# Order of the GpSimd stream in the modulation phase: streaming the row weights against modulating the context tokens

A Trainium2 kernel in raw Bass, reviewed for correctness before it was run.

## The reference

~~~python
import jax, jax.numpy as jnp
from jax import lax
import numpy as np
D_MODEL = 2048
BATCH = 1
SEQ = 256
DEPTH = 1
GRID_W = 64
CTX_LEN = 256
D_MIX = D_MODEL
HEAD_DIM = 128
D_ATTN = D_MIX // 2
N_Q_HEADS = D_ATTN // HEAD_DIM
N_KV_HEADS = 2
Q_PER_KV = N_Q_HEADS // N_KV_HEADS
D_KV = N_KV_HEADS * HEAD_DIM
WINDOW = 128
BLOCK = 128
D_GMLP = D_MIX // 4
N_GMLP_HEADS = D_GMLP // HEAD_DIM
GMLP_CHUNK = 128
D_CONV = D_MIX - D_ATTN - D_GMLP
CONV_WIDTH = 31
Q_END = D_ATTN
K_END = Q_END + D_KV
V_END = K_END + D_KV
G_END = V_END + 2 * D_GMLP
D_IN = G_END + 2 * D_CONV
N_EXPERTS = 16
N_EXPERT_GROUPS = 4
EXPERTS_PER_GROUP = N_EXPERTS // N_EXPERT_GROUPS
TOP_K = 2
D_EXPERT = 1024
ROPE_THETA = 10000.0
EPS = 1e-6
NEG_INF = -1e30
kernel_name = 'hybrid_parallel_heads_dit_block'
def rmsnorm(x, g):
    xf = x.astype(jnp.float32)
    y = xf * lax.rsqrt(jnp.mean(xf * xf, axis=-1, keepdims=True) + EPS)
    return (y * g.astype(jnp.float32)).astype(x.dtype)
def layernorm(x, g, b):
    xf = x.astype(jnp.float32)
    mu = jnp.mean(xf, axis=-1, keepdims=True)
    xc = xf - mu
    var = jnp.mean(xc * xc, axis=-1, keepdims=True)
    y = xc * lax.rsqrt(var + EPS) * g.astype(jnp.float32) + b.astype(jnp.float32)
    return y.astype(x.dtype)
def modulate(x, shift, scale):
    return x * (1 + scale) + shift
def axial_rope_tables(n_tokens):
    rows = n_tokens // GRID_W
    row = jnp.repeat(jnp.arange(rows, dtype=jnp.float32), GRID_W)
    col = jnp.tile(jnp.arange(GRID_W, dtype=jnp.float32), rows)
    n_freq = HEAD_DIM // 4
    inv_freq = ROPE_THETA ** (-jnp.arange(n_freq, dtype=jnp.float32) / n_freq)
    ang = jnp.concatenate([row[:, None] * inv_freq, col[:, None] * inv_freq], axis=-1)
    return jnp.cos(ang)[None, :, None, :], jnp.sin(ang)[None, :, None, :]
def apply_rope(x, cos, sin):
    cos = cos.astype(x.dtype)
    sin = sin.astype(x.dtype)
    x1, x2 = x[..., :HEAD_DIM // 2], x[..., HEAD_DIM // 2:]
    return jnp.concatenate([x1 * cos - x2 * sin, x1 * sin + x2 * cos], axis=-1)
def split_heads(z, n_heads):
    return z.reshape(z.shape[0], z.shape[1], n_heads, HEAD_DIM)
def kv_heads(z_kv, k_g):
    k = rmsnorm(split_heads(z_kv[..., :D_KV], N_KV_HEADS), k_g)
    v = split_heads(z_kv[..., D_KV:], N_KV_HEADS)
    return k, v
def window_attention(q, k, v, k_c, v_c, sink):
    B, S = q.shape[0], q.shape[1]
    nb = S // BLOCK
    scale = HEAD_DIM ** -0.5
    qb = q.reshape(B, nb, BLOCK, N_KV_HEADS, Q_PER_KV, HEAD_DIM)
    pad = ((0, 0), (BLOCK, BLOCK), (0, 0), (0, 0))
    kp = jnp.pad(k, pad).reshape(B, nb + 2, BLOCK, N_KV_HEADS, HEAD_DIM)
    vp = jnp.pad(v, pad).reshape(B, nb + 2, BLOCK, N_KV_HEADS, HEAD_DIM)
    kb = jnp.concatenate([kp[:, :-2], kp[:, 1:-1], kp[:, 2:]], axis=2)
    vb = jnp.concatenate([vp[:, :-2], vp[:, 1:-1], vp[:, 2:]], axis=2)
    s_loc = jnp.einsum('bnqhgd,bnkhd->bhgnqk', qb, kb).astype(jnp.float32) * scale
    qpos = jnp.arange(nb)[:, None] * BLOCK + jnp.arange(BLOCK)[None, :]
    kpos = (jnp.arange(nb)[:, None] - 1) * BLOCK + jnp.arange(3 * BLOCK)[None, :]
    valid = ((jnp.abs(kpos[:, None, :] - qpos[:, :, None]) <= WINDOW)
             & (kpos[:, None, :] >= 0) & (kpos[:, None, :] < S))
    s_loc = jnp.where(valid, s_loc, NEG_INF)
    s_ctx = jnp.einsum('bnqhgd,blhd->bhgnql', qb, k_c).astype(jnp.float32) * scale
    s_sink = jnp.broadcast_to(sink.astype(jnp.float32).reshape(N_KV_HEADS, Q_PER_KV)[None, :, :, None, None, None],
                              s_loc.shape[:-1] + (1,))
    p = jax.nn.softmax(jnp.concatenate([s_loc, s_ctx, s_sink], axis=-1), axis=-1)
    n_loc = 3 * BLOCK
    n_ctx = k_c.shape[1]
    p_loc = p[..., :n_loc].astype(v.dtype)
    p_ctx = p[..., n_loc:n_loc + n_ctx].astype(v.dtype)
    o = (jnp.einsum('bhgnqk,bnkhd->bnqhgd', p_loc, vb)
         + jnp.einsum('bhgnql,blhd->bnqhgd', p_ctx, v_c))
    return o.reshape(B, S, N_Q_HEADS * HEAD_DIM)
def context_attention(q_c, k_c, v_c, sink):
    B, L = q_c.shape[0], q_c.shape[1]
    scale = HEAD_DIM ** -0.5
    qg = q_c.reshape(B, L, N_KV_HEADS, Q_PER_KV, HEAD_DIM)
    s = jnp.einsum('blhgd,bmhd->bhglm', qg, k_c).astype(jnp.float32) * scale
    s_sink = jnp.broadcast_to(sink.astype(jnp.float32).reshape(N_KV_HEADS, Q_PER_KV)[None, :, :, None, None],
                              s.shape[:-1] + (1,))
    p = jax.nn.softmax(jnp.concatenate([s, s_sink], axis=-1), axis=-1)
    o = jnp.einsum('bhglm,bmhd->blhgd', p[..., :L].astype(v_c.dtype), v_c)
    return o.reshape(B, L, N_Q_HEADS * HEAD_DIM)
def chunk_gmlp(z, ln_g, ln_b, w_s, b_s):
    B, T = z.shape[0], z.shape[1]
    z = jax.nn.gelu(z)
    u, v = z[..., :D_GMLP], z[..., D_GMLP:]
    v = layernorm(v, ln_g, ln_b)
    vc = v.reshape(B, T // GMLP_CHUNK, GMLP_CHUNK, N_GMLP_HEADS, HEAD_DIM)
    mixed = jnp.einsum('hpq,bnqhd->bnphd', w_s, vc) + b_s.T[:, :, None]
    return u * mixed.reshape(B, T, D_GMLP)
def conformer_conv(z, w_dw, b_dw, ln_g, ln_b):
    a, g = z[..., :D_CONV], z[..., D_CONV:]
    y = a * jax.nn.sigmoid(g)
    y = lax.conv_general_dilated(y, w_dw[:, None, :].astype(y.dtype), window_strides=(1,),
                                 padding=((CONV_WIDTH // 2, CONV_WIDTH // 2),),
                                 dimension_numbers=('NWC', 'WIO', 'NWC'),
                                 feature_group_count=D_CONV) + b_dw
    return jax.nn.silu(layernorm(y, ln_g, ln_b))
def grouped_moe(x, w_router, router_bias, w_gate, w_up, w_down):
    B, T = x.shape[0], x.shape[1]
    scores = jax.nn.sigmoid((x @ w_router).astype(jnp.float32))
    sel = scores + router_bias.astype(jnp.float32)
    grp = sel.reshape(B, T, N_EXPERT_GROUPS, EXPERTS_PER_GROUP)
    grp_score = lax.top_k(grp, 2)[0].sum(axis=-1)
    gmask = jax.nn.one_hot(jnp.argmax(grp_score, axis=-1), N_EXPERT_GROUPS, dtype=jnp.bool_)
    masked = jnp.where(jnp.repeat(gmask, EXPERTS_PER_GROUP, axis=-1), sel, NEG_INF)
    _, idx = lax.top_k(masked, TOP_K)
    chosen = jnp.take_along_axis(scores, idx, axis=-1)
    gates = chosen / jnp.sum(chosen, axis=-1, keepdims=True)
    combine = jnp.einsum('btk,btke->bte', gates, jax.nn.one_hot(idx, N_EXPERTS, dtype=jnp.float32)).astype(x.dtype)
    y = jnp.zeros_like(x)
    for e in range(N_EXPERTS):
        h = jax.nn.silu(x @ w_gate[e]) * (x @ w_up[e])
        y = y + combine[..., e:e + 1] * (h @ w_down[e])
    return y
def setup_inputs(seed: int = 0) -> dict:
    key = jax.random.key(seed)
    ks = jax.random.split(key, 26)
    f32 = jnp.float32
    D = D_MODEL
    def nrm(k, shape, s):
        return jax.random.normal(k, shape, f32) * s
    return {
        'x': nrm(ks[0], (BATCH, SEQ, D), 1.0),
        'c': nrm(ks[1], (BATCH, D), 1.0),
        'ctx': nrm(ks[2], (BATCH, CTX_LEN, D), 1.0),
        'c_ctx': nrm(ks[3], (D,), 1.0),
        'w_mod': nrm(ks[4], (DEPTH, D, 6 * D), 0.5 * D ** -0.5),
        'b_mod': nrm(ks[5], (DEPTH, 6 * D), 0.02),
        'norm_mix_g': 1.0 + nrm(ks[6], (DEPTH, D), 0.02),
        'norm_ffn_g': 1.0 + nrm(ks[7], (DEPTH, D), 0.02),
        'w_in': nrm(ks[8], (DEPTH, D, D_IN), D ** -0.5),
        'w_out': nrm(ks[9], (DEPTH, D_MIX, D), D_MIX ** -0.5),
        'q_norm_g': 1.0 + nrm(ks[10], (DEPTH, HEAD_DIM), 0.02),
        'k_norm_g': 1.0 + nrm(ks[11], (DEPTH, HEAD_DIM), 0.02),
        'attn_sink': nrm(ks[12], (DEPTH, N_Q_HEADS), 0.5),
        'gmlp_ln_g': 1.0 + nrm(ks[13], (DEPTH, D_GMLP), 0.02),
        'gmlp_ln_b': nrm(ks[14], (DEPTH, D_GMLP), 0.02),
        'gmlp_w_s': nrm(ks[15], (DEPTH, N_GMLP_HEADS, GMLP_CHUNK, GMLP_CHUNK), GMLP_CHUNK ** -0.5),
        'gmlp_b_s': 1.0 + nrm(ks[16], (DEPTH, N_GMLP_HEADS, GMLP_CHUNK), 0.02),
        'conv_w': nrm(ks[17], (DEPTH, CONV_WIDTH, D_CONV), CONV_WIDTH ** -0.5),
        'conv_b': nrm(ks[18], (DEPTH, D_CONV), 0.02),
        'conv_ln_g': 1.0 + nrm(ks[19], (DEPTH, D_CONV), 0.02),
        'conv_ln_b': nrm(ks[20], (DEPTH, D_CONV), 0.02),
        'w_router': nrm(ks[21], (D, N_EXPERTS), D ** -0.5),
        'router_bias': nrm(ks[22], (N_EXPERTS,), 0.01),
        'w_gate': nrm(ks[23], (DEPTH, N_EXPERTS, D, D_EXPERT), D ** -0.5),
        'w_up': nrm(ks[24], (DEPTH, N_EXPERTS, D, D_EXPERT), D ** -0.5),
        'w_down': nrm(ks[25], (DEPTH, N_EXPERTS, D_EXPERT, D), D_EXPERT ** -0.5),
    }
def reference(x, c, ctx, c_ctx, w_mod, b_mod, norm_mix_g, norm_ffn_g, w_in, w_out, q_norm_g, k_norm_g,
              attn_sink, gmlp_ln_g, gmlp_ln_b, gmlp_w_s, gmlp_b_s, conv_w, conv_b, conv_ln_g, conv_ln_b,
              w_router, router_bias, w_gate, w_up, w_down):
    L = ctx.shape[1]
    cos, sin = axial_rope_tables(x.shape[1])
    silu_c = jax.nn.silu(c)
    silu_cc = jax.nn.silu(c_ctx)
    h_l, h_c = x, ctx
    for layer in range(DEPTH):
        last = layer == DEPTH - 1
        w_in_l = w_in[layer]
        mod_l = jnp.split((silu_c @ w_mod[layer] + b_mod[layer])[:, None, :], 6, axis=-1)
        mod_c = jnp.split(silu_cc @ w_mod[layer] + b_mod[layer], 6, axis=-1)
        n_l = modulate(rmsnorm(h_l, norm_mix_g[layer]), mod_l[0], mod_l[1])
        n_c = modulate(rmsnorm(h_c, norm_mix_g[layer]), mod_c[0], mod_c[1])
        z_l = n_l @ w_in_l
        if last:
            z_c = n_c @ w_in_l[:, Q_END:V_END]
            kv_c = z_c
        else:
            z_c = n_c @ w_in_l
            kv_c = z_c[..., Q_END:V_END]
        k_c, v_c = kv_heads(kv_c, k_norm_g[layer])
        q_l = apply_rope(rmsnorm(split_heads(z_l[..., :Q_END], N_Q_HEADS), q_norm_g[layer]), cos, sin)
        k_l, v_l = kv_heads(z_l[..., Q_END:V_END], k_norm_g[layer])
        k_l = apply_rope(k_l, cos, sin)
        attn_l = window_attention(q_l, k_l, v_l, k_c, v_c, attn_sink[layer])
        gm_l = chunk_gmlp(z_l[..., V_END:G_END], gmlp_ln_g[layer], gmlp_ln_b[layer], gmlp_w_s[layer], gmlp_b_s[layer])
        cv_l = conformer_conv(z_l[..., G_END:], conv_w[layer], conv_b[layer], conv_ln_g[layer], conv_ln_b[layer])
        out_l = jnp.concatenate([attn_l, gm_l, cv_l], axis=-1) @ w_out[layer]
        if not last:
            q_c = rmsnorm(split_heads(z_c[..., :Q_END], N_Q_HEADS), q_norm_g[layer])
            attn_c = context_attention(q_c, k_c, v_c, attn_sink[layer])
            gm_c = chunk_gmlp(z_c[..., V_END:G_END], gmlp_ln_g[layer], gmlp_ln_b[layer], gmlp_w_s[layer], gmlp_b_s[layer])
            cv_c = conformer_conv(z_c[..., G_END:], conv_w[layer], conv_b[layer], conv_ln_g[layer], conv_ln_b[layer])
            out_c = jnp.concatenate([attn_c, gm_c, cv_c], axis=-1) @ w_out[layer]
            h_c = h_c + mod_c[2] * out_c
        h_l = h_l + mod_l[2] * out_l
        m_l = modulate(rmsnorm(h_l, norm_ffn_g[layer]), mod_l[3], mod_l[4])
        if last:
            h_l = h_l + mod_l[5] * grouped_moe(m_l, w_router, router_bias, w_gate[layer], w_up[layer], w_down[layer])
        else:
            m_c = modulate(rmsnorm(h_c, norm_ffn_g[layer]), mod_c[3], mod_c[4])
            y = grouped_moe(jnp.concatenate([m_c, m_l], axis=1), w_router, router_bias,
                            w_gate[layer], w_up[layer], w_down[layer])
            h_c = h_c + mod_c[5] * y[:, :L]
            h_l = h_l + mod_l[5] * y[:, L:]
    return h_l
_drawn_inputs = setup_inputs
def setup_inputs(seed=0):
    import zlib
    import numpy as np
    out = dict(_drawn_inputs(seed))
    spreads = {}
    factors = {'norm_mix_g': 5.218,
     'q_norm_g': 24.207,
     'k_norm_g': 25.789,
     'attn_sink': 8.0,
     'gmlp_ln_g': 33.024,
     'gmlp_ln_b': 34.322,
     'gmlp_b_s': 32.171,
     'conv_b': 64.0,
     'conv_ln_g': 200.0,
     'conv_ln_b': 64.0,
     'norm_ffn_g': 8.0,
     'router_bias': 7.804}
    for name, (base, spread) in spreads.items():
        noise = np.random.default_rng([zlib.crc32(name.encode()), seed]).standard_normal(out[name].shape)
        drawn = base * np.exp(spread * noise) if base else spread * noise
        out[name] = __import__('jax').numpy.asarray(drawn.astype(out[name].dtype))
    for name, factor in factors.items():
        out[name] = (out[name] * factor).astype(out[name].dtype)
    return out
~~~

## The kernel before

This version deadlocked:

~~~text
DeadlockException: Deadlock detected!
simulate(): machine quiescent with 19 timeline(s) still parked — deadlock:
  core 0 I-118: parked on SemWait { wait: SyncWait { sync_type: semaphore, id: 140, ant_name: Some("slot_free"), wait_mode: sem_ge_imm, wait_value: Some(32), wait_reg: None }, receive_overhead_ns: 0 }
  core 0 I-392: parked on SemWait { wait: SyncWait { sync_type: semaphore, id: 149, ant_name: Some("ctxT_saved"), wait_mode: sem_ge_imm, wait_value: Some(4), wait_reg: None }, receive_overhead_ns: 35 }
  core 0 I-393: parked on DeviceAcquire { device: Engine { engine: Pool, component: WAIT_STAGE }, role: OTHER, parts: DeviceParts { mask: 65535, mode: 0 } }
  core 0 I-394: parked on DeviceAcquire { device: Engine { engine: Pool, component: WAIT_STAGE }, role: OTHER, parts: DeviceParts { mask: 65535, mode: 0 } }
  core 0 I-395: parked on DeviceAcquire { device: Engine { engine: Pool, component: WAIT_STAGE }, role: OTHER, parts: DeviceParts { mask: 65535, mode: 0 } }
  core 0 I-397: parked on DeviceAcquire { device: Engine { engine: Pool, component: WAIT_STAGE }, role: OTHER, parts: DeviceParts { mask: 65535, mode: 0 } }
  core 0 I-399: parked on DeviceAcquire { device: Engine { engine: Pool, component: WAIT_STAGE }, role: OTHER, parts: DeviceParts { mask: 65535, mode: 0 } }
  core 0 I-5007: parked on SemWait { wait: SyncWait { sync_type: semaphore, id: 148, ant_name: Some("ctxT_done"), wait_mode: sem_ge_imm, wait_value: Some(3), wait_reg: None }, receive_overhead_ns: 8 }
[cut]
~~~

Parts that the change does not touch are left out, as marked.

~~~python
from contextlib import ExitStack
import numpy as np
import concourse.bass as bass
from concourse import mybir
F32 = mybir.dt.float32
I32 = mybir.dt.int32
ALU = mybir.AluOpType
ACT = mybir.ActivationFunctionType
AX = mybir.AxisListType
P = 128
D = 2048
KT = D // P
SEQ = 256
TT = SEQ // P
HD = 128
NH, NKV = 8, 2
GRID_W = 64
CW = 31
PAD = CW // 2
NE, NG, EPG = 16, 4, 4
FE = 1024
EPS = 1e-6
BIG = 1e30
N = 512
SLOTS = 8
PRE_SLOTS = 6
HALF = D // 2
HALF_SLOTS = 4
CH = 2048
BASE, REST = 32, 64
BLK = BASE + REST
NBLK = -(-SEQ // BLK)
CAND = NBLK * NE
JOBS = NE + (2 * SEQ - NE) // BLK + 1
NUMBERS = 3 * JOBS
JCH = 24
FIRST_SUMS = (0, 2, 2, 3)
OUT_PIECES = [(0, 0, 1024), (0, 1024, 2048), (1, 0, 1024), (1, 1024, 1536), (1, 1536, 2048)]
JPAIR = JCH // 2
FIRST_EXPERT = NE - 1
GROUPS = [("a", 2560), ("g", 3072), ("q0", 0), ("kv", 1024), ("q1", 512), ("v", 2048), ("u", 1536)]
# ... lines 42 to 95 left out
SCHEDULE = make_schedule()
CHUNK_STEPS = [s for s in SCHEDULE if s[0] in ("mod", "wout", "gate") or (s[0] == "win" and s[2] % 4 == 0)]
NPRE = len(CHUNK_STEPS)
NUMBER = {s: n for n, s in enumerate(CHUNK_STEPS)}
def constants():
# ... lines 101 to 105 left out
    col = np.tile(np.arange(GRID_W, dtype=f), rows)
# ... lines 107 to 142 left out
PARAM_COLS = [("c", 32), ("gains", 32), ("b_s", 4), ("cv_g", 4), ("cv_b", 4), ("b_mix", 32),
              ("conv", 4 * (CW + 1)), ("w_sT", 4 * P), ("qk_gain", 2 * HD), ("sink", NH), ("rbias", NE),
              ("gm_gb", 2 * N), ("wr", KT * NE)]
PARAM_AT, PARAMS = {}, 0
# ... lines 147 to 149 left out
FIRST_PARAMS = PARAM_AT["conv"][0]
CONST_AT, ALL_COLS, _ = constants()
CONST_COLS = CONST_AT["cos"][0]
def build(nc, x, ctx, params, consts, b_half, b_gate, w_mix, w_half, w_gmod, w_in, w_out, w_gate, w_up, w_down, out):
    with ExitStack() as stack:
        def sb(name, shape, dt=F32):
            return stack.enter_context(nc.sbuf_tensor(name, shape, dt))
        def sem(name):
            return stack.enter_context(nc.semaphore(name))
# ... lines 159 to 206 left out
        nT = nT_all[:, 0:KT * 2 * SEQ].rearrange("p (k t) -> p k t", k=KT)
        hrT = nT_all[:, TT * D:2 * TT * D].rearrange("p (k t) -> p k t", k=KT)
        def part(buf, at, n):
            return buf[:, at:at + n]
        oh_rows, oh_second = probs[:, :, 0:BLK], probs[:, :, BLK:2 * BLK]
        spare, spare2 = early[:, 1, :], once[:, 0:CH]
        xg = part(spare, 0, KT * BLK).rearrange("p (k s) -> p k s", k=KT)
        xg_second = part(big, TT * D, KT * BLK).rearrange("p (k s) -> p k s", k=KT)
        spread_T = [part(spare, 1536 + 256 * i, 256).rearrange("p (t n) -> p t n", t=TT) for i in range(2)]
        outs = [part(spare2, 0, N), part(spare2, N, 2 * N).rearrange("p (h n) -> p h n", h=2)]
        hT = [part(spare2, 3 * N, 256), part(bufA, 0, 512)]
        silu_g = [part(bufA, 512, 256), part(work, 0, 512)]
        hidden = [part(bufA, 768, 256), part(work, 512, 512)]
        oh_out = [part(bufB, 256 * i, 256).rearrange("p (t s) -> p t s", t=TT) for i in range(2)]
        bc = work[:, 0:3 * SEQ].rearrange("p (i t) -> p i t", i=3)
        rt = heads[:, 0:24 * TT * NE].rearrange("p (i t e) -> p i t e", i=24, t=TT)
        yT_flat = yT[:].rearrange("p c t -> p (c t)")
        probsT = yT_flat[:, 0:4 * SEQ].rearrange("p (k t) -> p k t", k=4)
        cand = yT_flat[:, 0:4 * CAND].rearrange("p (t i c) -> p t i c", t=TT, i=2)
        candT = yT_flat[0:CAND, 256:768].rearrange("c (t i p) -> c t i p", t=TT, i=2)
        job = yT_flat[:, 768:768 + 4 * JOBS].rearrange("p (i t j) -> p i t j", i=2, t=TT)
        qT = early[:, 0, :].rearrange("p (h t) -> p h t", h=NH)
        kT = early[:, 1, 0:1024].rearrange("p (h t) -> p h t", h=NKV)
        vtok = early[:, 1, 1024:2048].rearrange("p (t n) -> p t n", t=2 * TT)
        gate_b = early[:, 0, :]
        gate_out = [early[:, 0, 0:N], early[:, 0, N:3 * N].rearrange("p (h n) -> p h n", h=2)]
        MORE = 2 * TT * D + TT * D + P
        job_pairs = [ring[:, i:i + 2, :].rearrange("p s n -> p (s n)") for i in (6, 0, 2, 4)]
        job_pairs += [big[:, MORE:MORE + 2 * CH], late[:, 0:2 * CH]]
        job_pairs += [nT_all[:, 0:2 * CH], big[:, TT * D:2 * TT * D], once[:]]
        total = nT_all[:, 0:TT * D].rearrange("p (t d) -> p t d", t=TT)
        first_pairs = (0, 1, 8, 2, 3, 6, 7, 4, 5, 0, 1, 2)
        next_pairs = (3, 4, 5, 0, 1, 2, 3, 4, 5, 0, 1, 2)
        acc = bufB[:].rearrange("p (c t) -> p c t", c=4)
        aT = bufA[:].rearrange("p (c t) -> p c t", c=4)
        vbuf = bufA[:].rearrange("p (t n) -> p t n", t=TT)
        ubuf = bufB[:].rearrange("p (t n) -> p t n", t=TT)
        mix_g, ffn_g = par("gains")[:, 0:16], par("gains")[:, 16:32]
        b_s, cv_g, cv_b = par("b_s"), par("cv_g"), par("cv_b")
        b_mix = par("b_mix").rearrange("p (s k) -> p s k", s=2)
        half_slots = ring[:, PRE_SLOTS:SLOTS, :].rearrange("p s (h n) -> p (s h) n", h=2)
        ps = stack.enter_context(nc.psum_tensor("ps", [P, 8, N], F32))
        Z = [ps[:, i, :] for i in range(4)]
        S = [ps[:, 4, :], ps[:, 5, :]]
        C = [ps[:, 2, :], ps[:, 3, :]]
        T, M = ps[:, 6, :], ps[:, 7, :]
        Gb, Ub, Db = [ps[:, 1, 0:256], ps[:, 0, :]], [ps[:, 3, 0:256], ps[:, 2, :]], [ps[:, 0, :], ps[:, 2:4, :]]
        spreads = ps[:, 3, :].rearrange("p (i n) -> p i n", i=2)
        Yb = ps[:, 4:8, :]
        pair = {A_: 0, G_: 2, Q0_: 4, KV_: 0, Q1_: 4, V_: 0, U_: 4}
        par_in, const_in, table_in, tok_in, ctx_in, rest_in, misc_in = (sem(s) for s in (
            "par_in", "const_in", "table_in", "tok_in", "ctx_in", "rest_in", "misc_in"))
        half_in = [sem(f"half_in{i}") for i in range(HALF_SLOTS)]
        bias_in, half_zero = sem("bias_in"), sem("half_zero")
        half_step, half_done, half_saved = sem("half_step"), sem("half_done"), sem("half_saved")
        shift_done = sem("shift_done")
        gate_bias_in, gate_saved = sem("gate_bias_in"), sem("gate_saved")
        first_ready, first_saved = sem("first_ready"), sem("first_saved")
        half_scaled = sem("half_scaled")
        half_free = sem("half_free")
        landed = [sem(f"landed{i}") for i in range(SLOTS)]
        job_landed = [sem(f"job_landed{i}") for i in range(len(job_pairs))]
        slot_free = sem("slot_free")
        zeroed = sem("zeroed")
        silu_done = sem("silu_done")
        sumsq_done, scaled, tokT_done = sem("sumsq_done"), sem("scaled"), sem("tokT_done")
        tokT_act, tokT_dve = sem("tokT_act"), sem("tokT_dve")
        ctxT_done, ctxT_saved = sem("ctxT_done"), sem("ctxT_saved")
        row_done, row_saved, ext_done, modcol_saved = (sem(s) for s in (
            "row_done", "row_saved", "ext_done", "modcol_saved"))
        scale_done, nT_ready, nC_ready = sem("scale_done"), sem("nT_ready"), sem("nC_ready")
        a_saved, g_saved, conv_done = (sem(s) for s in ("a_saved", "g_saved", "conv_done"))
        csum_done, centred, csq_saved, csq_done, cnorm = (sem(s) for s in (
            "csum_done", "centred", "csq_saved", "csq_done", "cnorm"))
        conv_saved, csq_read = sem("conv_saved"), sem("csq_read")
        sq_saved, qk_read, v_saved, rope_done, headT_done, headT_saved = (sem(s) for s in (
            "sq_saved", "qk_read", "v_saved", "rope_done", "headT_done", "headT_saved"))
        score_done, neg_max, exp_done, den_done, probs_done, pT_done, pT0_saved, pT1_saved, pv_done, pv_saved = (
            sem(s) for s in ("score_done", "neg_max", "exp_done", "den_done", "probs_done", "pT_done",
                             "pT0_saved", "pT1_saved", "pv_done", "pv_saved"))
        gelu_v, v_ready, spatial_done, mixed_saved, gelu_u, gated, gatedT_done, gatedT_saved = (
            sem(s) for s in ("gelu_v", "v_ready", "spatial_done", "mixed_saved", "gelu_u", "gated",
                             "gatedT_done", "gatedT_saved"))
        bcast_done, bcast_saved = sem("bcast_done"), sem("bcast_saved")
        h_ready, hT_done, hT_saved, hsq_done, wr_ready = (sem(s) for s in (
            "h_ready", "hT_done", "hT_saved", "hsq_done", "wr_ready"))
        logit_done, logit_saved, score_saved, rbias_row, mask_ready, pos_done, cand_ready, candT_done = (
            sem(s) for s in ("logit_done", "logit_saved", "score_saved", "rbias_row", "mask_ready",
                             "pos_done", "cand_ready", "candT_done"))
        count_saved, order_done, table_oh, table_done, table_ready = (sem(s) for s in (
            "count_saved", "order_done", "table_oh", "table_done", "table_ready"))
        oh_ready, gathered, next_gathered, xg_ready, silu_saved, hidden_ready, total_ready = (sem(s) for s in (
            "oh_ready", "gathered", "next_gathered", "xg_ready", "silu_saved", "hidden_ready", "total_ready"))
        ehT_done, ehT_saved, scattered, summed = (sem(s) for s in (
            "ehT_done", "ehT_saved", "scattered", "summed"))
        outs_saved = [sem("outs0_saved"), sem("outs1_saved")]
        out_ready, out_sent = sem("out_ready"), sem("out_sent")
        dve_step, spread_saved = sem("dve_step"), sem("spread_saved")
        first_kind = sem("first_kind")
        block = stack.enter_context(nc.Block())
        def place(n):
            return (n - NPRE) % PRE_SLOTS
        def slot(n):
            return ring[:, place(n), :]
        def used_chunk(n):
            return PRE_SLOTS + n + 1
        def used(g):
            return used_chunk(NUMBER["win", g, 12])
        def used_out(g):
            return used_chunk(NUMBER["wout", g, 3])
        def used_job(i):
            return used_chunk(NPRE + i)
        def loads(s, j, p):
            each = next_pairs.count(s)
            return j * each + (first_pairs.count(s) - each + next_pairs[:p + 1].count(s))
        def last_use(p):
            s = next_pairs[p]
            if s in next_pairs[:p]:
                return 2 * max(q for q in range(p) if next_pairs[q] == s) + 1
            return 2 * max(q for q in range(JPAIR) if s in (first_pairs[q], next_pairs[q])) + 1 - JCH
        dve_count = [0]
        def link(ins):
            dve_count[0] += 1
            ins.then_inc(dve_step, 1)
            nc.vector.wait_ge(dve_step, dve_count[0])
        @block.sync
        def _(sp):
            sp.dma_start(param[:, 0:FIRST_PARAMS], params[:, 0:FIRST_PARAMS]).then_inc(par_in, 16)
            sp.dma_start(ident, consts[:, 0:P]).then_inc(const_in, 16)
            for n, (kind, *at) in enumerate(CHUNK_STEPS):
                sp.wait_ge(slot_free, n + 1)
                if kind == "mod":
                    b, p, q = at
                    src = w_mix[(b * 2 + p) * 4 + q]
                elif kind == "win":
                    src = w_in[at[0] * 4 + at[1] // 4]
                elif kind == "wout":
                    src = w_out[at[0] * 4 + at[1]]
                else:
                    src = w_gmod[at[0]]
                sp.dma_start(slot(n), src).then_inc(landed[place(n)], 16)
                if n == PRE_SLOTS - 1:
                    sp.dma_start(const[:, P:], consts[:, P:CONST_COLS]).then_inc(table_in, 16)
            weights = (w_gate, w_up, w_down)
            for i in (5, 2, 0, 1, 3, 4, 6, 7, 8, 9, 10, 11):
                s = first_pairs[i]
                if s == 6:
                    sp.wait_ge(slot_free, used(U_))
                elif s == 8:
                    sp.wait_ge(half_free, 8)
                    sp.wait_ge(gatedT_done, 1)
                    sp.wait_ge(half_step, HALF_SLOTS + 6 * KT)
                elif s == 7:
                    sp.wait_ge(slot_free, used_out(3))
                elif s == 4:
                    sp.wait_ge(logit_done, 1)
                elif s == 5:
                    sp.wait_ge(cand_ready, 1)
                elif i < 9:
                    sp.wait_ge(slot_free, used_job(2 * s + 1 - SLOTS))
                else:
                    sp.wait_ge(slot_free, used_job(2 * first_pairs.index(s) + 1))
                sp.dma_start(job_pairs[s], weights[i // 4][FIRST_EXPERT, i % 4]).then_inc(job_landed[s], 16)
            sp.wait_ge(table_ready, 1)
            jobs = sp.value_load(n_i[0:1, NUMBERS:NUMBERS + 1], min_val=2, max_val=JOBS - 1)
            with sp.Fori(1, jobs) as j:
                e = sp.value_load(n_i[0:1, bass.ds(j, 1)], min_val=0, max_val=NE - 1)
                for i in range(JPAIR):
                    sp.wait_ge(slot_free, j * JCH + used_job(last_use(i)))
                    w = weights[i // 4][bass.ds(e, 1)].rearrange("e i p n -> (e i p) n")
                    s = next_pairs[i]
                    sp.dma_start(job_pairs[s], w[(i % 4) * P:(i % 4 + 1) * P, :]).then_inc(job_landed[s], 16)
            for q, (t, a, b) in enumerate(OUT_PIECES):
                sp.wait_ge(out_ready, q + 1)
                sp.dma_start(out[t * P:(t + 1) * P, a:b], total[:, t, a:b]).then_inc(out_sent, 16)
            sp.wait_ge(out_sent, 16 * len(OUT_PIECES))
        @block.gpsimd
        def _(pool):
            pool.memset(silu_c[:], 0.0).then_inc(zeroed, 1)
            pool.memset(yT[:], 0.0).then_inc(zeroed, 1)
            pool.memset(small[:, 63:64], 0.0).then_inc(slot_free, PRE_SLOTS)
            pool.memset(small[:, 61:62], 0.0).then_inc(summed, 4)
            pool.memset(small[:, 62:63], 0.0).then_inc(scattered, 4)
            pool.wait_ge(ctx_in, 16 * TT)
            pool.dma_start(heads[:, 0:ALL_COLS - CONST_COLS], consts[:, CONST_COLS:ALL_COLS]).then_inc(misc_in, 16)
            pool.dma_start(param[:, FIRST_PARAMS:PARAMS], params[:, FIRST_PARAMS:PARAMS]).then_inc(rest_in, 16)
            def start_half(i):
                pool.wait_ge(half_free, i + 1)
                pool.memset(halves[:, i % 2, :], 0.0).then_inc(half_zero, 1)
                pool.wait_ge(half_zero, i + 1)
                pool.dma_start(halves[0:1, i % 2, :], b_half[:, i * HALF:(i + 1) * HALF]).then_inc(bias_in, 16)
            def load_rows(m):
                if m % KT == 0:
                    start_half(m // KT)
                pool.wait_ge(half_step, m + 1)
                pool.dma_start(half_slots[:, m % HALF_SLOTS, :], w_half[m]).then_inc(half_in[m % HALF_SLOTS], 16)
            pool.memset(small[:, 60:61], 0.0).then_inc(half_free, 2)
            pool.memset(small[:, 59:60], 0.0).then_inc(half_step, HALF_SLOTS)
            for b in range(4):
                pool.wait_ge(scale_done, b + 1)
                pool.wait_ge(ctxT_saved, 2 * b + 2)
                for k in range(4 * b, 4 * b + 4):
                    pool.tensor_scalar(nT[:, k, SEQ:2 * SEQ], nT[:, k, SEQ:2 * SEQ], scale_mix[:, k, 1:2],
                                       modcol[:, 0, k, 1:2], ALU.mult, ALU.add).then_inc(nC_ready, 1)
                if b:
                    ahead = sum(FIRST_SUMS[:b])
                    for m in range(ahead + HALF_SLOTS - FIRST_SUMS[b - 1] if b > 1 else 0, ahead + HALF_SLOTS):
                        load_rows(m)
            pool.wait_ge(ext_done, 8)
            pool.dma_start(modrow[:, 1, :], b_gate[:, :]).then_inc(gate_bias_in, 16)
            for m in range(sum(FIRST_SUMS[:3]) + HALF_SLOTS, 6 * KT):
                load_rows(m)
        @block.tensor
        def _(pe):
            pe.wait_ge(const_in, 16)
            pe.wait_ge(silu_done, 1)
            for step in SCHEDULE:
                kind = step[0]
                n = NUMBER.get(step if kind != "win" else (kind, step[1], step[2] // 4 * 4))
                if n is not None:
                    pe.wait_ge(landed[place(n)], 16 * len(range(n, -1, -PRE_SLOTS)))
                if kind == "mod":
                    b, p, c4 = step[1:]
                    if c4 == 0:
                        if b:
                            pe.wait_ge(modcol_saved, 2 * b + p - 1)
                        if b > 1:
                            pe.wait_ge(ctxT_saved, 2 * (b - 2) + p + 1)
                    for i in range(4):
                        mm = pe.matmul((T if p else M)[32 * i:32 * i + 32, :], silu_c[:, 4 * c4 + i, :],
                                       slot(n)[:, i * N:(i + 1) * N], start=(c4 == 0), stop=(c4 == 3))
                    mm.then_inc(slot_free, 1)
                elif kind == "ext":
                    b, p = step[1:]
                    pe.wait_ge(row_saved, 2 * b + p + 1)
                    if b == 0 and p == 0:
                        pe.wait_ge(table_in, 16)
                    for q in range(4):
                        mm = pe.matmul((T if p else M)[:, 2 * q:2 * q + 2], modrow[:, p, q * P:(q + 1) * P],
                                       k_("sel"), start=True, stop=True)
                    mm.then_inc(ext_done, 1)
                elif kind == "tok":
                    t = step[1]
                    pe.wait_ge(scaled, t + 1)
                    for q in range(4):
                        if t >= 1:
                            pe.wait_ge(tokT_act if q % 2 else tokT_dve, 2 * (t - 1) + q // 2 + 1)
                        for i in range(4):
                            k = 4 * q + i
                            mm = pe.transpose(Z[q][:, i * P:(i + 1) * P], early[:, t % 2, k * P:(k + 1) * P], ident)
                        mm.then_inc(tokT_done, 1)
                elif kind == "ctx":
                    b, i = step[1:]
                    pe.wait_ge(scaled, TT + i + 1)
                    pe.wait_ge(modcol_saved, 2 * min(b + 1, 3) + i + 1)
                    for q in range(4):
                        mm = pe.transpose((T if i else M)[:, q * P:(q + 1) * P],
                                          early[:, i, (4 * b + q) * P:(4 * b + q + 1) * P], ident)
                    mm.then_inc(ctxT_done, 1)
                elif kind == "half":
                    i = step[1]
                    pe.wait_ge(half_step, HALF_SLOTS + KT * (i + 1))
                    if i == 0:
                        pe.wait_ge(gate_saved, 1)
                    else:
                        pe.wait_ge(half_saved, i)
                    if i == 2:
                        pe.wait_ge(bcast_saved, 4)
                    if i < 2:
                        for r in range(2):
                            b = 2 * (i % 2) + r
                            mm = pe.matmul(M[32 * b:32 * b + 32, :], ones[:, 0:32],
                                           halves[:, i % 2, r * N:(r + 1) * N], start=True, stop=True)
                    else:
                        for q in range(8):
                            mm = pe.matmul(M[:, q:q + 1], halves[:, i % 2, q * P:(q + 1) * P], ones[:, 0:1],
                                           start=True, stop=True)
                    mm.then_inc(half_free, 1)
                elif kind == "gate":
                    k = step[1]
                    if k == 0:
                        pe.wait_ge(modcol_saved, 8)
                        pe.wait_ge(ctxT_saved, 8)
                    for i in range(4):
                        mm = pe.matmul(M[32 * i:32 * i + 32, :], silu_c[:, k, :], slot(n)[:, i * N:(i + 1) * N],
                                       start=(k == 0), stop=(k == KT - 1))
                    mm.then_inc(slot_free, 1)
                elif kind == "bcast":
                    i = step[1]
                    if i == 0:
                        pe.wait_ge(half_saved, 2)
                    else:
                        pe.wait_ge(bcast_saved, i)
                    pe.matmul(M, k_("spread")[:, i * P:(i + 1) * P], modrow[:, 0, :], start=True, stop=True) \
                        .then_inc(bcast_done, 1)
                elif kind == "win":
                    g, k = step[1:]
                    if k == 0:
                        if g == A_:
                            pe.wait_ge(tokT_act, 4)
                            pe.wait_ge(tokT_dve, 4)
                        elif g == Q0_:
                            pe.wait_ge(rest_in, 16)
                        elif g == KV_:
                            pe.wait_ge(a_saved, 1)
                            pe.wait_ge(g_saved, 1)
                        elif g == Q1_:
                            pe.wait_ge(headT_saved, 1)
                        elif g == V_:
                            pe.wait_ge(qk_read, 2)
                            pe.wait_ge(v_saved, 2)
                        elif g == U_:
                            pe.wait_ge(headT_saved, 3)
                    b = pair[g]
                    w = slot(n).rearrange("p (k n) -> p k n", k=4)[:, k % 4, :]
                    if g == A_:
                        pe.wait_ge(nT_ready, k + 1)
                    if g in (A_, G_):
                        for q in range(4):
                            mm = pe.matmul(Z[b + q // 2][:, (q % 2) * SEQ:(q % 2 + 1) * SEQ],
                                           w[:, q * P:(q + 1) * P], nT[:, k, 0:SEQ],
                                           start=(k == 0 and q % 2 == 0), stop=(k == KT - 1),
                                           skip_group_check=True)
                    else:
                        for t in range(TT):
                            mm = pe.matmul(ps[:, b + t, :], nT[:, k, t * P:(t + 1) * P], w,
                                           start=(k == 0), stop=(k == KT - 1))
                    if g == KV_:
                        pe.wait_ge(nC_ready, k + 1)
                        for t in range(TT):
                            mm = pe.matmul(C[t], nT[:, k, SEQ + t * P:SEQ + (t + 1) * P], w,
                                           start=(k == 0), stop=(k == KT - 1))
                    if k % 4 == 3:
                        mm.then_inc(slot_free, 1)
                elif kind == "convsum":
                    pe.wait_ge(conv_done, 1)
                    pe.wait_ge(modcol_saved, 8)
                    for q in range(4):
                        mm = pe.matmul(T[:, 0:SEQ], ones, acc[:, q, :], start=(q == 0), stop=(q == 3))
                    mm.then_inc(csum_done, 1)
                elif kind == "convsq":
                    pe.wait_ge(csq_saved, 1)
                    for q in range(4):
                        mm = pe.matmul(T[:, SEQ:2 * SEQ], ones, aT[:, q, :], start=(q == 0), stop=(q == 3))
                    mm.then_inc(csq_done, 1)
                elif kind == "kT":
                    pe.wait_ge(rope_done, 2)
                    pe.wait_ge(v_saved, 2)
                    for t in range(2 * TT):
                        for h in range(NKV):
                            mm = pe.transpose(C[t // 2][:, h * SEQ + (t % 2) * P:h * SEQ + (t % 2 + 1) * P],
                                              heads[:, t * SEQ + h * HD:t * SEQ + (h + 1) * HD], ident)
                    mm.then_inc(headT_done, 1)
                elif kind == "qT":
                    pe.wait_ge(rope_done, 3 if step[1] else 1)
                    for t in range(TT):
                        for h in range(4):
                            mm = pe.transpose(S[t][:, h * P:(h + 1) * P],
                                              heads[:, t * N + h * HD:t * N + (h + 1) * HD], ident)
                    mm.then_inc(headT_done, 1)
                elif kind == "head":
                    h, part = step[1:]
                    kv = h // (NH // NKV)
                    if part == 0:
                        if h == 0:
                            pe.wait_ge(headT_saved, 2)
                        if h == 4:
                            pe.wait_ge(headT_saved, 3)
                        for t in range(TT):
                            if h:
                                pe.wait_ge(pv_saved if t else pT1_saved, h)
                            pe.matmul(C[t], qT[:, h, t * P:(t + 1) * P], kT[:, kv, :], start=True, stop=True)
                            mm = pe.matmul(C[t][:, (1 - t) * P:(2 - t) * P], ident, k_(f"mask{t}"),
                                           start=False, stop=True, skip_group_check=True)
                        mm.then_inc(score_done, 1)
                    elif part == 1:
                        pe.wait_ge(probs_done, h + 1)
                        if h == 0:
                            pe.wait_ge(csq_read, 1)
                        if h:
                            pe.wait_ge(pT0_saved, h)
                        for t in range(TT):
                            for q in range(4):
                                mm = pe.transpose((C[0] if t else T)[:, q * P:(q + 1) * P],
                                                  probs[:, t, q * P:(q + 1) * P], ident)
                            mm.then_inc(pT_done, 1)
                    else:
                        pe.wait_ge(pT0_saved, h + 1)
                        pe.wait_ge(pT1_saved, h + 1)
                        for q in range(4):
                            mm = pe.matmul(C[1][:, 0:SEQ], vtok[:, q, kv * HD:(kv + 1) * HD], probsT[:, q, :],
                                           start=(q == 0), stop=(q == 3))
                        mm.then_inc(pv_done, 1)
                elif kind == "spatial":
                    pe.wait_ge(v_ready, 1)
                    pe.wait_ge(pT0_saved, NH)
                    pe.wait_ge(pT1_saved, NH)
                    for t in range(TT):
                        for h in range(4):
                            mm = pe.matmul((C[0] if t else T)[:, h * P:(h + 1) * P], w_sT[:, h, :],
                                           vbuf[:, t, h * HD:(h + 1) * HD], start=True, stop=True)
                    mm.then_inc(spatial_done, 1)
                elif kind == "gated":
                    pe.wait_ge(gated, 1)
                    for t in range(TT):
                        for h in range(4):
                            mm = pe.transpose((C[0] if t else T)[:, h * P:(h + 1) * P],
                                              ubuf[:, t, h * HD:(h + 1) * HD], ident)
# ... lines 615 to 761 left out
            def gather(j, i, one_hot, adds):
# ... lines 763 to 770 left out
                mm.then_inc(next_gathered, 1)
            def experts(j, parts, first=False, place=None, ahead=(0, 1)):
                def arrived(i):
                    p = i // 2
# ... lines 775 to 784 left out
                for m, out_b in ((0, Gb), (1, Ub)):
                    if m == 1 and first:
                        table()
                    elif m == 1:
                        if place:
                            pe.wait_ge(xg_ready, j + 1)
                        scatter(j, 0, parts=ahead)
                    for i in range(8):
                        w = arrived(8 * m + i).rearrange("p (k f) -> p k f", k=2)
# ... lines 794 to 808 left out
                if not first:
                    scatter(j, 1, parts=ahead)
                pe.wait_ge(hidden_ready, j + 1)
                for i in parts:
# ... lines 813 to 854 left out
            with pe.If(many_pairs):
                with loop(0, many_pairs) as i:
                    experts(i * 2 + 1, (0,), place="lead")
                    experts(i * 2 + 2, (0, 1), place="second", ahead=(0,))
            pairs, mid_pairs = count(2), count(3)
            with pe.If(mid_pairs):
                with loop(many_pairs, pairs) as i:
                    experts(i * 2 + 1, (0,), place="lead")
                    experts(i * 2 + 2, (1,), place="second", ahead=(0,))
            rest = count(4)
            jobs = pe.value_load(n_i[0:1, NUMBERS:NUMBERS + 1], min_val=2, max_val=JOBS - 1)
# ... lines 866 to 1089 left out
        def _(dve):
# ... lines 1091 to 1111 left out
            def sum_rows(n):
                for m in range(half_count[0], half_count[0] + n):
                    if m % KT == 0:
                        dve.wait_ge(bias_in, 16 * (m // KT + 1))
                    dve.wait_ge(half_in[m % HALF_SLOTS], 16 * (m // HALF_SLOTS + 1))
                    dve.wait_ge(half_step, HALF_SLOTS + m)
                    total = halves[:, m // KT % 2, :]
                    stt(total, half_slots[:, m % HALF_SLOTS, :], silu_c[:, m % KT, 0:1], total, ALU.mult, ALU.add) \
                        .then_inc(half_step, 1)
                half_count[0] += n
# ... lines 1122 to 1136 left out
            for b in range(4):
# ... lines 1138 to 1150 left out
                if b == 1:
# ... lines 1152 to 1154 left out
                    for i in range(2):
                        for t in range(TT):
# ... lines 1157 to 1159 left out
                            for a in (0, 64):
                                link(tt(rope[:, 2 * i + 1, t, a:a + 64], sn[:, a:a + 64], g[:, 64 - a:128 - a], ALU.mult))
                sum_rows(FIRST_SUMS[b])
                if b < 3:
                    save_modcol(b + 1, 0)
# ... lines 1165 to 1508 left out
def kernel(**inputs):
# ... lines 1510 to 1553 left out
    for name, v in packed.items():
        v = np.ascontiguousarray(v, dtype=np.float32)
        arrays[name + "_dram"] = v
        args.append(nc.dram_tensor(name + "_dram", v.shape, F32, kind="ExternalInput").ap())
    out = nc.dram_tensor("out_dram", (SEQ, D), F32, kind="ExternalOutput").ap()
# ... lines 1559 to 1562 left out
~~~

## The change

The GpSimd queue has two jobs in the modulation blocks: in each of the four it applies scale and shift to the context columns of `nT`, and from block 1 on it also streams `w_half` rows into `half_slots` for the Vector engine's running sums. The new order issues the row loads as soon as `scale_done` shows that the block has been reached. Only then does the queue wait for the transposed context and modulate it. The Vector engine's early `sum_rows` calls thus find their rows without depending on the context transposes of the same block.

~~~diff
--- before.py
+++ after.py
@@ -403,16 +403,16 @@
             pool.memset(small[:, 60:61], 0.0).then_inc(half_free, 2)
             pool.memset(small[:, 59:60], 0.0).then_inc(half_step, HALF_SLOTS)
             for b in range(4):
                 pool.wait_ge(scale_done, b + 1)
+                if b:
+                    ahead = sum(FIRST_SUMS[:b])
+                    for m in range(ahead + HALF_SLOTS - FIRST_SUMS[b - 1] if b > 1 else 0, ahead + HALF_SLOTS):
+                        load_rows(m)
                 pool.wait_ge(ctxT_saved, 2 * b + 2)
                 for k in range(4 * b, 4 * b + 4):
                     pool.tensor_scalar(nT[:, k, SEQ:2 * SEQ], nT[:, k, SEQ:2 * SEQ], scale_mix[:, k, 1:2],
                                        modcol[:, 0, k, 1:2], ALU.mult, ALU.add).then_inc(nC_ready, 1)
-                if b:
-                    ahead = sum(FIRST_SUMS[:b])
-                    for m in range(ahead + HALF_SLOTS - FIRST_SUMS[b - 1] if b > 1 else 0, ahead + HALF_SLOTS):
-                        load_rows(m)
             pool.wait_ge(ext_done, 8)
             pool.dma_start(modrow[:, 1, :], b_gate[:, :]).then_inc(gate_bias_in, 16)
             for m in range(sum(FIRST_SUMS[:3]) + HALF_SLOTS, 6 * KT):
                 load_rows(m)
~~~

## The check

The check is the build for the chip, then a run in the instruction-level simulator with its race detector on. The run must end, and the outputs must be finite and agree with the reference within bounds. The ways it can end:

A. it passes
B. a data race: two accesses to the same memory (SBUF, PSUM or DRAM) that nothing orders, a PSUM bank conflict among them
C. a semaphore race: a wait that different increments can meet, or an increment or clear that is not ordered with a wait and can change what the wait sees
D. deadlock or hang: instructions wait on each other for ever, whether the build finds the cycle, the simulator stops, or the run times out
E. NaN or inf turns up in an output or on the way
F. wrong values: finite, but they differ from the reference by more than the check allows
G. a read of memory that was never written or still holds another tile's data, or an access out of bounds
H. the build refuses the kernel: no space, an operand or instruction that the hardware rules do not allow, or a check of the builder such as low-precision accumulation
I. the chip stops the program with an error

## The review, before the run

**The old cycle.** In block 1 the Vector engine runs `sum_rows(2)`, which needs `bias_in` and `half_in[0..1]`. GpSimd issued those loads only after `ctxT_saved >= 4`. That count needs `ctx(1,0)`, which waits for `modcol_saved >= 2*2+0+1 = 5`. The fifth increment comes from `save_modcol(2, 0)`, which stands after `sum_rows` in the Vector stream. The log agrees: GpSimd is parked on `ctxT_saved >= 4`, and a wait for `ctxT_done >= 3` is parked as well.

**New order, trip by trip.**
- b=0: no loads. `ctxT_saved >= 2` needs `modcol_saved` 3 and 4. Both fall before the block-1 sums if column (b,1) is saved ahead of `scale_done` b+1, as the data flow requires.
- b=1: `scale_done >= 2` was already passed in the deadlocked run, so it comes before the sums. `load_rows(0..3)` wait for `half_step` 1..4, which the initial memset gives. Sums 0 and 1 run, `modcol_saved` reaches 5, and `ctx(1,·)` follows.
- b=2: `ahead=2`, so m=4,5 wait for `half_step` 5 and 6, given by sums 0 and 1. The Vector engine's sums 2 and 3 use rows already loaded in b=1.
- b=3: `ahead=4`, so m=6,7 wait for `half_step` 7 and 8, given by sums 2 and 3. Sum 6 needs GpSimd past the b=2 wait `ctxT_saved >= 6`. That needs `modcol_saved` 7 (after sums 2,3) and 8 (saved before `scale_done` 4). No cycle.
- The tail starts at `4+4 = 8` and runs to 95, with no row skipped or repeated.

**Buffers.**
- `half_slots`: load m waits for `half_step >= m+1`, so sum m-4 has finished. Safe.
- `halves`: memset, then `half_zero`, then the bias DMA, then `bias_in`. Reuse at i=2 waits for `half_free >= 3`, the end of half 0. Safe.
- Ring places 6 and 7 lie outside `place(n)`, which is modulo 6. The expert load into them comes, in SP order, after the pair that waits for `half_step` 4+96. Safe.
- In b=1, where the loads begin, their earlier start loses only the `ctxT_saved >= 4` order. `ctxT_saved >= 2` still precedes it, hence all four `scaled` tiles, so scratch from the norm phase should be finished.
- `nT` context columns: still written after `ctxT_saved`, and KV matmuls still wait for `nC_ready`.

**Semaphores.** The Trainium skill's page "DMA: Bandwidth & Descriptors" wants one semaphore per transfer in flight. `half_in` has four for four slots, and each is reissued only after its last wait was used. `bias_in` is spaced by a whole half. `half_step` gets 4 from GpSimd and then ones from the Vector engine, and the first sum waits for that 4.

**Least trusted place.** Banks M and T at the end of the `ctx` steps, which the deadlocked run never reached. `mod(b)` waits for `ctxT_saved` of block b-2, which covers `ctx(0)` and `ctx(1)`. `ctx(3,i)` has only `modcol_saved >= 7+i`, the same count as `ctx(2,i)`. No visible line makes it wait for the `ctx(2,i)` copy out of the bank. Order could come through `nT_ready` in the "a" matmuls between them, if the engine that copies the context also makes those increments after its copy. Otherwise this is a write over a bank that another engine may still be reading, which the skill's "PSUM — Partial Sum Buffer" page calls a collision. The schedule and that engine's stream are not shown. If this wait already stood in an earlier working version, the order exists.

**Numerics and legality.** The same instructions on the same operands are only reordered, and sums keep their order. Shapes and dtypes are unchanged, so a refusal by the build or wrong values are unlikely.

Chances: A 53%, B 22%, C 3%, D 12%, E 1%, F 4%, G 3%, H 1%, I 1%.

Forecast: A

## The result

The version failed with a data race.

~~~text
PsumBankConflict: PSUM bank conflict (core 0): PE WRITE(ps) and the earlier Activation READ(ps) both use PSUM bank 6, partitions 0-31, and nothing orders them: the earlier instruction is Activation instruction #27 and engine PE is only synchronized with Activation instructions through #26. Two engines may not access one 2048-byte PSUM bank within the same 32-partition quadrant at the same time, reads included and whether or not their bytes overlap (here partitions 0-127 on Activation and 0-127 on PE): the bank is one single-ported RAM per partition and the hardware does not arbitrate. On trn2 the NEFF runs to completion and NRT reports TRAINIUM_NC_ERROR_TYPE_PSUM_COLLISION (NRT_EXEC_COMPLETED_WITH_ERR, code 1004), a colliding read can return corrupted data and a colliding Activation or DVE write is mostly dropped; measured for every pairing of a PE write, an Activation read or write and a DVE read or write in one block, clean across quadrants and across banks. Order the two with a semaphore wait, or put them on different banks. (neuron-cc's scheduler fences such pairs, in a pass concourse does not run; Tile serializes the accesses to each PSUM bank.)
Prior Instruction I-5022 : ACT TensorCopy wait:S[ctxT_done]>=6 out=[dt.float32@big_set+12672:[[16512, 128], [512, 4], [1, 128]]] in=[dt.float32@ps_set+3072:[[4096, 128], [1, 512]]]  update:S[ctxT_saved]++1
Current Instruction I-1150 :  PE Matmult wait:S[modcol_saved]>=8 out=[dt.float32@ps_set+3072:[[4096, 128], [1, 128]]] in=[dt.float32@const_set:[[1856, 128], [1, 128]], dt.float32@early_set+3584:[[4096, 128], [1, 128]]] start_tensor_calc=True stop_tensor_calc=True is_transpose=True tile_size=(128, 128) tile_position=(0, 0) 
~~~

## The repair

A later version passed the same check. Against the failing version:

~~~diff
--- before.py
+++ after.py
@@ -453,18 +453,20 @@
                             pe.wait_ge(tokT_act if q % 2 else tokT_dve, 2 * (t - 1) + q // 2 + 1)
                         for i in range(4):
                             k = 4 * q + i
                             mm = pe.transpose(Z[q][:, i * P:(i + 1) * P], early[:, t % 2, k * P:(k + 1) * P], ident)
                         mm.then_inc(tokT_done, 1)
                 elif kind == "ctx":
                     b, i = step[1:]
                     pe.wait_ge(scaled, TT + i + 1)
                     pe.wait_ge(modcol_saved, 2 * min(b + 1, 3) + i + 1)
+                    if b == 3:
+                        pe.wait_ge(ctxT_saved, 2 * (b - 1) + i + 1)
                     for q in range(4):
                         mm = pe.transpose((T if i else M)[:, q * P:(q + 1) * P],
                                           early[:, i, (4 * b + q) * P:(4 * b + q + 1) * P], ident)
                     mm.then_inc(ctxT_done, 1)
                 elif kind == "half":
                     i = step[1]
                     pe.wait_ge(half_step, HALF_SLOTS + KT * (i + 1))
                     if i == 0:
                         pe.wait_ge(gate_saved, 1)
~~~

## Why

**Which instructions clash.** The tool names PSUM bank 6. In the code that is `T, M = ps[:, 6, :], ps[:, 7, :]`, and `ps_set+3072` is 6 × 512. The `ctx` steps with i = 1 write bank `T`.

- The earlier instruction, I-5022, is an Activation copy that waits for `ctxT_done>=6`. The `ctx` steps raise `ctxT_done` once each, two per block, so the sixth is `ctx(2,1)`. The copy reads all 512 columns of bank 6 and then raises `ctxT_saved`.
- The later instruction, I-1150, is a PE transpose whose input starts at `early_set+3584`. That is 2048 + 12 × 128, so i = 1 and 4b + q = 12: the first transpose of `ctx(3,1)`. Its wait, `modcol_saved>=8`, fits.

So `ctx(3,1)` overwrites bank `T` while nothing shows that the copy of `ctx(2,1)` has finished reading it.

**Why the wait does not help.** The line is `pe.wait_ge(modcol_saved, 2 * min(b + 1, 3) + i + 1)`. For i = 1 it gives 4, 6, 8, 8 over b = 0..3. The clamp makes `ctx(3,1)` wait for the count that `ctx(2,1)` already waited for. On one PE stream that wait is already met and adds no order.

For b = 1 and 2 the wait does protect the bank, indirectly. It demands the saved result of `mod(b+1, i)`. In that step, `pe.wait_ge(ctxT_saved, 2 * (b - 2) + p + 1)`, read with block b+1, asks for 2(b−1)+i+1, the copy of `ctx(b-1, i)`. So `mod(2)` covers `ctx(0)` and `mod(3)` covers `ctx(1)`. There is no `mod(4)`, so nothing in this chain covers `ctx(2)` before `ctx(3)`.

The `ctx` step's other wait, on `scaled`, does not depend on b. No other path closed the gap either: PE was synchronized with Activation only through #26, and the copy is #27.

**Part played by the change.** The faulty lines are in the PE stream and were not edited. The earlier version stopped with waits parked on `ctxT_saved` ≥ 4 and `ctxT_done` ≥ 3, before `ctx(2,1)` had been copied. Moving `load_rows` ahead of the GpSimd wait let this run go beyond that point and exposed the missing order.

**The repair.** It adds, in the `ctx` step:

`if b == 3:`
`pe.wait_ge(ctxT_saved, 2 * (b - 1) + i + 1)`

For i = 1 this asks for 6, the count that the copy of `ctx(2,1)` completes; for i = 0 it asks for 5. PE now waits for the read before it writes the bank, so this is a cure and not a way of silencing the check. The copies depend on `ctx(2,·)`, which stand earlier in the PE stream, and the pass of the later version shows that the wait adds no cycle. The shown diff changes nothing else; the GpSimd order stays, and that version passed.

**Not settled.** The report names only bank 6. `ctx(3,0)` has the same clamped wait on bank 7, and the evidence does not say why it was not reported first, nor which engine copies that bank. Nor does it show what values the unordered run would have produced.

## On a chip

It could do harm: by the Trainium skill's page "PSUM — Partial Sum Buffer", a PE write that meets a ScalarE read in the same bank and quadrant is not arbitrated, ends with status 1004 and can give the reader wrong data, here context columns of `nT`. Whether the two would meet in time on a chip depends on what PE does between the two `ctx` steps, and that was not run.

## The review in hindsight

The review found the cause and chose the wrong letter. It wrote that "`ctx(3,i)` has only `modcol_saved >= 7+i`, the same count as `ctx(2,i)`", and that "No visible line makes it wait for the `ctx(2,i)` copy out of the bank." That is the reported clash, yet B received 22% and A 53%.

Two conditional rescues were allowed to outweigh it. One was that "Order could come through `nT_ready`", which rests on the Activation stream, left out above, so it could not be checked. The other was "If this wait already stood in an earlier working version, the order exists." No working version was in evidence. The only earlier run shown had deadlocked, and the review itself noted that it never reached these steps.

The printed code leaned towards a fault. `mod` carries an explicit `ctxT_saved` wait for the bank it takes over. `gate` at k = 0 waits for both `modcol_saved` 8 and `ctxT_saved` 8, so there the modulation count is not used in place of the copy count. `ctx(3,i)` is the one reuse of these banks by the `ctx` steps for which the chain through `mod` runs out, because `min(b + 1, 3)` saturates.

The analysis of the GpSimd reordering agrees with the run, which got past the old deadlock.

## What to carry to other kernels

When a wait value contains a clamp such as `min(b + 1, 3)`, write out the values over all trips: on a semaphore that only counts up, a value the same engine has already waited for orders nothing new. Where a bank's reuse is protected through some intermediate step, check the last trip, for which that step may not exist, and wait there on the reader's own semaphore. After a deadlock is removed, treat the code beyond the old stopping point as never checked.
